# A change to a kernel

A Trainium2 kernel in raw Bass. Each change is traced through the code before it is run; then its result is given, and at the end why.

## The inputs

From the reference program:

~~~python
D_MODEL = 1024
BATCH = 1
SEQ = 256
DEPTH = 1
HEAD_DIM = 64
GDN_HEADS = 6
GDN_CONV = 4
GDN_CHUNK = 64
GDN_WIDTH = GDN_HEADS * HEAD_DIM
NSA_HEADS = 6
NSA_KV_HEADS = 2
NSA_GROUP = NSA_HEADS // NSA_KV_HEADS
NSA_WIDTH = NSA_HEADS * HEAD_DIM
NSA_KV_WIDTH = NSA_KV_HEADS * HEAD_DIM
CMP_LEN = 32
CMP_STRIDE = 16
CMP_HIDDEN = 256
SEL_BLOCK = 64
SEL_TOPK = 16
WINDOW = 512
Q_BLOCK = 128
FORCED_SCORE = 1e4
POOL_WINDOWS = (2, 4, 8, 16)
POOL_GROUP_DIM = 64
POOL_WIDTH = 4 * POOL_GROUP_DIM
D_MIX = GDN_WIDTH + NSA_WIDTH + POOL_WIDTH
IN_SPLITS = (3 * GDN_WIDTH, GDN_WIDTH, GDN_HEADS, GDN_HEADS, NSA_WIDTH, 6 * NSA_KV_WIDTH, 3 * NSA_HEADS, POOL_WIDTH)
D_IN = 3 * GDN_WIDTH + GDN_WIDTH + GDN_HEADS + GDN_HEADS + NSA_WIDTH + 6 * NSA_KV_WIDTH + 3 * NSA_HEADS + POOL_WIDTH
D_FF = 4 * D_MODEL
EPS = 1e-6
CHUNK = 64
FOX_HEADS = 8
FOX_HEAD_DIM = 64
FOX_WIDTH = FOX_HEADS * FOX_HEAD_DIM
DIFF_HEADS = 4
DIFF_HEAD_DIM = 64
DIFF_V_DIM = 2 * DIFF_HEAD_DIM
def setup_inputs(seed=0):
    out = dict(first_inputs(seed))
    for name, value in second_inputs(seed + 1).items():
        if name != "x":
            out[name + "_2"] = value
    return out
def setup_inputs(seed=0):
    import zlib
    import numpy as np
    out = dict(_drawn_inputs(seed))
    spreads = {}
    factors = {'norm_mix': 2.941,
     'gdn_norm': 5.953,
     'nsa_q_norm': 8.0,
     'nsa_k_norm': 8.0,
     'g_mix_2': 4.197,
     'lam_q1_2': 8.0,
     'lam_k1_2': 6.343,
     'lam_q2_2': 3.446,
     'lam_k2_2': 2.944,
     'g_subln_2': 4.478,
     'g_moe_2': 5.411,
     'b_group_2': 4.885,
     'b_expert_2': 6.787,
     'g_final_2': 5.639}
    for name, (base, spread) in spreads.items():
        noise = np.random.default_rng([zlib.crc32(name.encode()), seed]).standard_normal(out[name].shape)
        drawn = base * np.exp(spread * noise) if base else spread * noise
        out[name] = __import__('jax').numpy.asarray(drawn.astype(out[name].dtype))
    for name, factor in factors.items():
        out[name] = (out[name] * factor).astype(out[name].dtype)
    return out
~~~

## The kernel

This version passes the check below. Parts that the changes do not touch are left out, as marked.

~~~python
from contextlib import ExitStack
import numpy as np
# ... lines 3 to 8 stand in the diff
AX = mybir.AxisListType.X
P = 128
T = 256
NT = T // P
D = 1024
KD = D // P
# ... lines 15 to 17 left out
GH = 6
CHUNK = 64
NCH = T // CHUNK
GW = GH * HD
# ... lines 22 to 24 left out
NKV = 2
# ... lines 26 to 28 left out
CM = CMP_LEN * HD // P
POOLS = (2, 4, 8, 16)
FF = 4096
FT = FF // P
FOX = 8
DIF = 4
# ... lines 35 to 41 left out
CONSTS = {}
# ... lines 43 to 58 left out
        at, w = CONSTS[name]
# ... lines 60 to 95 left out
VEC = {}
# ... lines 97 to 99 left out
    VEC[_name] = (_at, _w)
    _at += _w
NVEC = _at
ROWS = {}
# ... lines 104 to 114 left out
GFIRST = {k: min(i for i, g in enumerate(GROUPS) if g[0] == k) for k in ("nsa", "fox", "dif")}
GLAST = {k: max(i for i, g in enumerate(GROUPS) if g[0] == k) + 1 for k in ("nsa", "fox", "dif")}
def attention_tasks(kind):
    first, last = GFIRST[kind], GLAST[kind]
# ... lines 119 to 125 left out
TASKS = [("vec",)]
# ... lines 127 to 148 left out
for _n in range(NCH):
    TASKS += [("wS", _n), ("qS", _n)]
    if _n < NCH - 1:
        TASKS.append(("kV", _n))
# ... lines 153 to 159 stand in the diff
TASKS += [("hT", 2, i) for i in range(4)]
# ... lines 161 to 166 left out
TASKS += [("foxY", i) for i in range(4)]
# ... lines 168 to 174 stand in the diff
BANKS = 8
WIN_COLS = [(0, 512), (512, 1024), (1024, 1536), (1536, 1932), (1932, 2444), (2444, 2700), (2700, 2974)]
WIN_LAST = [("qkv", 1), ("qkv", 3), ("z", 1), ("baq", 1), ("kv4", 1), ("kvw", 1), ("gu", 1)]
# ... lines 178 to 180 left out
UNITS = [(("win", i), WIN_LAST[i]) for i in range(7)]
# ... lines 182 to 185 left out
UNITS += [(("win2", i), W2_COLS[i][2]) for i in range(10)]
# ... lines 187 to 192 stand in the diff
        sems = {}
        def sb(name, shape, dt=F32):
            return ctx.enter_context(nc.sbuf_tensor(name, shape, dt))
        def sem(name):
            if name not in sems:
# ... lines 198 to 206 stand in the diff
        vT = sb("vT", [P, NVEC])
# ... lines 208 to 211 left out
        w_ff = sb("w_ff", [P, KD, FOX])
# ... lines 213 to 219 stand in the diff
            v = arena[:, at:at + n]
            if len(dims) == 2:
                v = v.rearrange("p (a b) -> p a b", b=dims[1])
            elif len(dims) == 3:
                v = v.rearrange("p (a b c) -> p a b c", b=dims[1], c=dims[2])
            elif len(dims) == 4:
                v = v.rearrange("p (a b c d) -> p a b c d", b=dims[1], c=dims[2], d=dims[3])
            return v
        used = [0]
        def tiny(*dims):
            n = int(np.prod(dims))
            at = used[0]
# ... lines 232 to 239 left out
        def const(name):
            at, w = CONSTS[name]
            return cst[:, at:at + w]
        def vec(name, i):
            return vT[:, VEC[name][0] + i:VEC[name][0] + i + 1]
        def row(name):
            at, w = ROWS[name]
# ... lines 247 to 253 left out
        alibi = bias_c[:, :].rearrange("p (h n) -> p h n", h=DIF)
# ... lines 255 to 260 stand in the diff
        nsa_qr = cut(6912, NT, NH * HD)
# ... lines 262 to 300 left out
        g_state = cut(14592, 3, P)
# ... lines 302 to 309 stand in the diff
        dqT = cut(11776, 2 * DIF, T)
        dkT = cut(13824, DIF, T)
        fv = cut(14848, NT, FOX * HD)
        dv = cut(15872, NT, 2 * DIF * HD)
# ... lines 314 to 318 left out
        oaT = cut(10752, 4, T)
# ... lines 320 to 325 stand in the diff
        act = cut(7168, 512)
# ... lines 327 to 348 left out
        ba, beta, g_log, g_t1, g_t2 = tiny(NT, 2 * GH), tiny(12), tiny(12), tiny(12), tiny(12)
# ... lines 350 to 362 left out
        def filled(eng, *task):
            eng.wait_ge(sem("psum_full"), TASK[task] + 1)
            return bank[TASK[task] % BANKS]
        def emptied(*task):
            return sem(f"bank_free{TASK[task] % BANKS}")
        def taken(eng, *task):
            eng.wait_ge(emptied(*task), TASK[task] // BANKS + 1)
        class Chain:
            def __init__(self, eng, name):
                self.eng, self.sem, self.n = eng, sem(name), 0
            def __call__(self, ins):
                self.n += 1
                ins.then_inc(self.sem, 1)
# ... lines 376 to 388 stand in the diff
                lo, hi = WIN_COLS[name[1]]
                return a["w_in"][0][:, lo:hi].rearrange("(k p) n -> p k n", p=P)
            if kind == "cmp1":
                return a["cmp_w1"][0, name[1]].rearrange("(k p) n -> p k n", p=P)
            if kind == "wout":
                return a["w_out"][0][:, name[1] * 512:(name[1] + 1) * 512].rearrange("(k p) n -> p k n", p=P)
            if kind == "w1":
                return a["w_ffn1"][0][:, name[1] * 512:(name[1] + 1) * 512].rearrange("(k p) n -> p k n", p=P)
            if kind == "w2":
                return a["w_ffn2"][0][name[1] * 512:(name[1] + 1) * 512, :].rearrange("(k p) n -> p k n", p=P)
            if kind == "win2":
                lo, hi = W2_COLS[name[1]][:2]
                return a["w_in_2"][0][:, lo:hi].rearrange("(k p) n -> p k n", p=P)
            if kind == "pa":
                return a["w_pa_2"][0].rearrange("(k p) n -> p k n", p=P)
            if kind == "pb":
                return a["w_pb_2"][0].rearrange("(k p) n -> p k n", p=P)
            return a["w_o_2"][0][:, name[1] * 512:(name[1] + 1) * 512].rearrange("(k p) n -> p k n", p=P)
# ... lines 407 to 413 stand in the diff
        block = ctx.enter_context(nc.Block())
        @block.sync
# ... lines 416 to 428 stand in the diff
                sp.dma_start(expert_view(k), src).then_inc(sem(f"landed{eslot[k]}"), 16)
# ... lines 430 to 437 stand in the diff
                    slot_free(k, it)
                    expert_unit(k, it)
            sp.wait_ge(sem("passes_known"), 1)
# ... lines 441 to 454 left out
        def _(pe):
# ... lines 456 to 463 left out
            def full(mm):
                mm.then_inc(sem("psum_full"), 1)
# ... lines 466 to 468 left out
            def turn_rows(stage):
                for i in range(4):
                    b = empty("hT", stage, i)
                    if i == 0:
                        pe.wait_ge(sem("xn_ready"), NT * (stage + 1))
# ... lines 474 to 478 left out
# ... lines 479 to 504 stand in the diff
            pe.wait_ge(sem("vrow_in"), 16 * len(VEC))
# ... lines 506 to 518 stand in the diff
# ... lines 519 to 743 left out
            for n in range(NCH):
                t, lo = n // 2, (n % 2) * CHUNK
# ... lines 746 to 774 left out
            for t in range(NT):
# ... lines 776 to 779 left out
# ... lines 780 to 803 stand in the diff
                                mm.then_inc(sem("w2_used"), 1)
            turn_rows(2)
# ... lines 806 to 828 stand in the diff
# ... lines 829 to 856 left out
# ... lines 857 to 871 stand in the diff
# ... lines 872 to 940 left out
        def _(dve):
            v = Chain(dve, "dve_own")
            TT, TS, STT, RED, CP = (nc.vector.tensor_tensor, nc.vector.tensor_scalar,
                                    nc.vector.scalar_tensor_tensor, nc.vector.tensor_reduce, nc.vector.tensor_copy)
            def normalize(stage):
                for t in range(NT):
# ... lines 947 to 950 left out
                    else:
                        v(ins)
                        v.own()
# ... lines 954 to 968 stand in the diff
                v.own()
                v(nc.vector.reciprocal(ap, ap))
            def add_to_x(*task):
# ... lines 972 to 974 left out
                TT(o, b[:, :], o, ALU.add).then_inc(emptied(*task), 1)
# ... lines 976 to 983 stand in the diff
                for s in range(1, CONV):
                    for j in range(n):
# ... lines 986 to 988 left out
                        if s == CONV - 1 and j == n - 1:
                            ins.then_inc(emptied("qkv", i), 1)
# ... lines 991 to 996 stand in the diff
            v.own()
            STT(g_t1, g_x, -1.0, g_x, ALU.mult, ALU.max).then_inc(sem("softplus_in"), 1)
# ... lines 999 to 1001 left out
            dve.wait_ge(sem("softplus_ln"), 1)
# ... lines 1003 to 1176 left out
            for lev in range(6):
                for bt in range(3):
                    u = slice(4 * bt, 4 * bt + 4)
                    b = filled(dve, "invP", lev, bt)[:, :].rearrange("p (u n) -> p u n", n=P)
                    TT(inv_p[:, u, :], b, over(invmask[:, lev, :], 4), ALU.mult).then_inc(emptied("invP", lev, bt), 1)
                for bt in range(3):
                    u = slice(4 * bt, 4 * bt + 4)
                    for name, m in ((("invQ", inv_d),) if lev < 5 else ()) + (("invR", inv_t),):
                        b = filled(dve, name, lev, bt)[:, :].rearrange("p (u n) -> p u n", n=P)
# ... lines 1186 to 1191 stand in the diff
                taken(dve, "u", t)
                TT(g_vn[r, t, :], g_u[r, t, :], b[r, 0:GW], ALU.subtract).then_inc(emptied("wS", n), 1)
# ... lines 1194 to 1217 left out
            v(TT(o12, o12, wide(go_rs, HD), ALU.mult))
# ... lines 1219 to 1232 stand in the diff
            for i in range(2):
# ... lines 1234 to 1237 left out
            v(STT(lam, lam_s[:, 1:2], -LAM0, lam_s[:, 0:1], ALU.add, ALU.subtract))
# ... lines 1239 to 1244 stand in the diff
            taken(dve, "ff")
            STT(f_t, f_x, -1.0, f_x, ALU.mult, ALU.max).then_inc(sem("softplus_in"), 1)
            dve.wait_ge(sem("softplus_ln"), 2)
            STT(f_log, f_x, 0.0, f_t, ALU.min, ALU.subtract).then_inc(sem("f_log_ready"), 1)
            def take_heads(name, dst, scale):
                dve.wait_ge(sem("zero_q"), 1)
                for i in range(2):
                    b = filled(dve, name, i)[:, :].rearrange("p (a b) -> p a b", b=T)
                    for hh in range(2):
                        r = slice(hh * HD, (hh + 1) * HD)
# ... lines 1255 to 1266 stand in the diff
                CP(dif_o[:, 4 * t:4 * t + 4, :].rearrange("p a b -> p (a b)"), filled(dve, "difO", t)[:, :])\
# ... lines 1268 to 1273 left out
            dve.wait_ge(sem("d_rs_ready"), 1)
# ... lines 1275 to 1298 stand in the diff
            TT(logit, b[:, 0:NT * W].rearrange("p (t n) -> p t n", t=NT), over(rows[:, at:at + W], NT), ALU.add)\
# ... lines 1300 to 1390 left out
        def _(act):
            c = Chain(act, "act_own")
            ACTV, CPY = nc.scalar.activation, ACT.Copy
            act.dma_start(cst[:, :], consts).then_inc(sem("const_in"), 16)
# ... lines 1395 to 1403 left out
                act.dma_start(vrow[at:at + w, :], src).then_inc(sem("vrow_in"), 16)
            for name, (at, w) in ROWS.items():
                src = {"a_log": a["a_log"][0], "dt_bias": a["dt_bias"][0], "gdn_norm": a["gdn_norm"][0],
# ... lines 1407 to 1418 left out
            at = 1536
# ... lines 1420 to 1425 left out
            def rms(stage, junk):
                for t in range(NT):
                    if 1 <= stage <= 3:
                        taken(act, ("mix", "ff2", "wo")[stage - 1], t, 1)
                    c(ACTV(junk[:, t, :], x_sb[:, t, :], ACT.Square, accum_out=ssx[:, stage, t:t + 1]))
# ... lines 1431 to 1453 stand in the diff
                    ins = ACTV(conv[:, f, :], b[:, j * T:(j + 1) * T], CPY, scale=vec("conv_w", (CONV - 1) * QF + f))
# ... lines 1455 to 1459 left out
            for t in range(NT):
                ACTV(z_silu[:, t, :], filled(act, "z", t)[:, 0:GW], ACT.Silu).then_inc(emptied("z", t), 1)
            for i in range(5):
                taken(act, "qkv", i)
                s = conv[:, 2 * i:2 * i + (2 if i < 4 else 1), :]
# ... lines 1465 to 1470 stand in the diff
                c(ACTV(beta[:, t * GH:(t + 1) * GH], b[:, 0:GH], ACT.Exp, scale=-1.0))
                if t == 1:
                    act.wait_ge(sem("rows_in"), 16 * len(ROWS))
                    ACTV(ealog, row("a_log"), ACT.Exp).then_inc(sem("small_exp"), 1)
                for j in range(NKV):
                    q = b[:, 2 * GH + j * NG * HD:2 * GH + (j + 1) * NG * HD].rearrange("p (g d) -> p g d", d=HD)
# ... lines 1477 to 1492 stand in the diff
                copy_out(nsa_v[:, t, 1, :], b[:, 2 * HD:4 * HD], "kvw", t)
            for t in range(NT):
                b = filled(act, "gu", t)
# ... lines 1496 to 1501 stand in the diff
# ... lines 1502 to 1523 left out
            def exps(g):
# ... lines 1525 to 1531 left out
                for i in range(n):
                    ins = ACTV(pr[:, i * W:(i + 1) * W], sc[:, i * W:(i + 1) * W], ACT.Exp,
                               bias=nmx[:, g % 2, i:i + 1], accum_out=esum[:, g % 2, i:i + 1])
# ... lines 1535 to 1556 left out
            last = b[:, 24:24 + NCH * GH].rearrange("p (n q two) -> p n q two", q=3, two=2)
# ... lines 1558 to 1568 left out
            def tile3(*task):
                return filled(act, *task)[:, 0:GW].rearrange("p (j n) -> p j n", n=P)
# ... lines 1571 to 1573 left out
            for t in range(NT):
                b = tile3("gT", "q", t)
                for hh in range(2):
                    r = slice(hh * HD, (hh + 1) * HD)
                    ins = ACTV(g_kbqT[r, hh::2, 1, t * P:(t + 1) * P], b[r, :, :], CPY)
# ... lines 1579 to 1584 stand in the diff
# ... lines 1585 to 1587 left out
# ... lines 1588 to 1637 stand in the diff
            ACTV(e21, e21, ACT.Exp).then_inc(sem("route_exp"), 1)
# ... lines 1639 to 1657 left out
        def _(pool):
            GT = nc.gpsimd.tensor_tensor
# ... lines 1660 to 1665 left out
            pool.wait_ge(sem("const_in"), 16)
# ... lines 1667 to 1671 left out
            GT(decay, decay, over(const("le_chunk"), 12), ALU.mult).then_inc(sem("decay_ready"), 1)
# ... lines 1673 to 1675 left out
# ... lines 1676 to 1682 stand in the diff
# ... lines 1683 to 1713 left out
~~~

## The check

Each version is built for the chip and then run in the instruction-level simulator with its race detector on. The run must end, and the outputs must be finite and agree with the reference within bounds. A version can fail by a data race, a semaphore race, a deadlock, NaN or inf, wrong values, a read of memory that it has not written, or a refusal by the build. The simulator fills memory that was never written with NaN and refuses most reads of bytes that still belong to an earlier tile.

## Change 1, to the kernel above

~~~diff
--- before.py
+++ after.py
@@ -3,6 +3,7 @@
 import concourse.bass as bass
 from concourse import mybir
 F32 = mybir.dt.float32
+F32R = mybir.dt.float32r
 I32 = mybir.dt.int32
 ALU = mybir.AluOpType
 ACT = mybir.ActivationFunctionType
@@ -153,7 +154,7 @@
     if _n % 2 == 1:
         TASKS.append(("o", _n // 2))
 TASKS += [("gdnY", t) for t in range(NT)]
-TASKS += [("mix", t, h) for t in range(NT) for h in range(2)]
+TASKS += [("mix", t, h) for h in range(2) for t in range(NT)]
 TASKS += [("hT", 1, i) for i in range(4)]
 TASKS += [("ff1", i) for i in range(FT // 2)]
 TASKS += [("ff2", t, h) for t in range(NT) for h in range(2)]
@@ -168,7 +169,7 @@
 TASKS += attention_tasks("dif")
 TASKS += [("difO", t) for t in range(NT)] + [("difT", t) for t in range(NT)]
 TASKS += [("pa", i) for i in range(4)] + [("pb", i) for i in range(4)]
-TASKS += [("wo", t, h) for t in range(NT) for h in range(2)]
+TASKS += [("wo", t, h) for h in range(2) for t in range(NT)]
 TASKS += [("hT", 3, i) for i in range(4)]
 TASKS += [("route",), ("rank",), ("count",)]
 TASK = {name: i for i, name in enumerate(TASKS)}
@@ -187,6 +188,10 @@
 UNITS += [(("pa",), ("pa", 3)), (("pb",), ("pb", 3))]
 UNITS += [(("wo2", h), ("wo", 1, h)) for h in range(2)]
 UNIT = {name: i for i, (name, _) in enumerate(UNITS)}
+SPLITS = [name for name, _ in UNITS if name[0] != "cmp1"]
+SPLIT = {name: i for i, name in enumerate(SPLITS)}
+PARTS = 4
+RAW = 2
 SLOTS = 6
 def mixer_block_kernel(nc, a, consts, band_c, alibi_c, out):
     with ExitStack() as ctx:
@@ -198,9 +203,18 @@
                 sems[name] = ctx.enter_context(nc.semaphore(name))
             return sems[name]
         bank = [ctx.enter_context(nc.psum_tensor(f"bank{i}", [P, 512], F32)) for i in range(BANKS)]
-        ring = sb("ring", [P, SLOTS, 4096])
+        twins = {}
+        def two_types(name, shape):
+            with nc.sbuf_tensor(name + "_r", shape, F32R) as twin:
+                twins[name] = twin
+            return sb(name, shape)
+        def rounded(ap):
+            return bass.AP(tensor=twins[ap.tensor.name], offset=ap.offset, ap=ap.ap)
+        def reread(ap):
+            return rounded(ap).bitcast(F32)
+        ring = two_types("ring", [P, SLOTS, 4096])
         x_sb = sb("x_sb", [P, NT, D])
-        yT = sb("yT", [P, KD, T])
+        yT = two_types("yT", [P, KD, T])
         cst = sb("cst", [P, NCONST])
         bias_c = sb("bias_c", [P, NBAND])
         vrow = sb("vrow", [NVEC, P])
@@ -213,7 +227,7 @@
         w_route = sb("w_route", [P, KD, NGRP + EXPERTS])
         passes = sb("passes", [1, 1], I32)
         AR = 19968
-        arena = sb("arena", [P, AR])
+        arena = two_types("arena", [P, AR])
         def cut(at, *dims):
             n = int(np.prod(dims))
             assert at + n <= AR
@@ -255,6 +269,8 @@
         invmask = const("invmask").rearrange("p (l n) -> p l n", l=6)
         xn = cut(0, NT, D)
         hT = cut(2048, KD, T)
+        hT_lo = [cut(15360, KD, T), yT[:, :, :], yT[:, :, :]]
+        y_lo = cut(16896, KD, T)
         conv = cut(4608, QF, T)
         z_silu = cut(19200, NT, GW)
         nsa_q = cut(6912, NT, NG * NKV, HD)
@@ -302,8 +318,11 @@
         g_upd = cut(14976, 3, P)
         g_osq = cut(15360, NT, GW)
         g_y = cut(16128, NT, GW)
-        ff_hT = cut(4608, FT, T)
-        ff_r = cut(12800, 2, 512)
+        ff_r = cut(0, 2, 512)
+        ff_main, ff_rest = cut(4096, FT - 2, T), cut(1024, 2, T)
+        ff_lo = cut(11776, FT, T)
+        def ff_hi(k, n=1):
+            return ff_main[:, k:k + n, :] if k < FT - 2 else ff_rest[:, k - FT + 2:k - FT + 2 + n, :]
         gates = cut(4608, 16, T)
         fqT = cut(8704, FOX, T)
         fkT = cut(10752, FOX // 2, T)
@@ -320,6 +339,8 @@
         obT = cut(13824, 4, T)
         dif_o = cut(16896, NT * DIF, 2 * HD)
         dif_sq = cut(17920, NT * DIF, 2 * HD)
+        oaT_lo, obT_lo = cut(8704, 4, T), cut(17920, 4, T)
+        y2_hi, y2_lo = cut(8704, KD, T), cut(11776, KD, T)
         mix_b = cut(14848, 2, 512)
         xg = cut(4608, 2, KD, P)
         act1 = cut(6656, 512)
@@ -376,13 +397,11 @@
             def own(self):
                 if self.n:
                     self.eng.wait_ge(self.sem, self.n)
-        def unit(name):
-            return ring[:, UNIT[name] % SLOTS, :]
         def landed(eng, name):
-            eng.wait_ge(sem(f"landed{UNIT[name] % SLOTS}"), 16 * (UNIT[name] // SLOTS + 1))
+            eng.wait_ge(sem(f"landed{UNIT[name] % RAW}"), 16 * (UNIT[name] // RAW + 1))
         NA = len(UNITS)
-        eslot = [(NA + k) % SLOTS for k in range(6)]
-        ebase = [len([u for u in range(NA) if u % SLOTS == s]) for s in eslot]
+        eslot = list(range(SLOTS))
+        ebase = [len([u for u in range(NA) if u % RAW == s]) if s < RAW else 0 for s in eslot]
         def unit_source(name):
             kind = name[0]
             if kind == "win":
@@ -407,7 +426,28 @@
         def unit_view(name):
             src = unit_source(name)
             k, n = src.shape[1], src.shape[2]
-            return unit(name)[:, 0:k * n].rearrange("p (k n) -> p k n", k=k)
+            return ring[:, UNIT[name] % RAW, 0:k * n].rearrange("p (k n) -> p k n", k=k)
+        def high_low(name):
+            src = unit_source(name)
+            k, n = src.shape[1], src.shape[2]
+            at = RAW + 2 * (SPLIT[name] % 2)
+            return [rounded(ring[:, at + i, 0:k * n].rearrange("p (k n) -> p k n", k=k)) for i in range(2)]
+        def split_step(name, q):
+            src = unit_source(name)
+            n = src.shape[1] * src.shape[2] // PARTS
+            at = RAW + 2 * (SPLIT[name] % 2)
+            cols = slice(q * n, (q + 1) * n)
+            return ring[:, UNIT[name] % RAW, cols], ring[:, at, cols], ring[:, at + 1, cols]
+        def split_free(eng, name):
+            s = SPLIT[name]
+            if s >= 2:
+                before, last = UNITS[UNIT[SPLITS[s - 2]]]
+                if last is None:
+                    eng.wait_ge(sem("w2_used"), before[1] + 1)
+                else:
+                    eng.wait_ge(sem("psum_full"), TASK[last] + 1)
+        def split_ready(eng, name):
+            eng.wait_ge(sem("lo_ready"), PARTS * (SPLIT[name] + 1))
         def expert_view(k):
             v = ring[:, eslot[k], :]
             return v.rearrange("p (k n) -> p k n", n=512 if k < 4 else D)
@@ -416,13 +456,16 @@
         def _(sp):
             sp.dma_start(x_sb[:, :, :], a["x"][0].rearrange("(t p) n -> p t n", p=P)).then_inc(sem("x_in"), 16)
             for u, (name, _) in enumerate(UNITS):
-                if u >= SLOTS:
-                    before, last = UNITS[u - SLOTS]
-                    if last is None:
-                        sp.wait_ge(sem("w2_used"), before[1] + 1)
+                if u == 0:
+                    sp.wait_ge(sem("const_in"), 16)
+                    sp.wait_ge(sem("vrow_in"), 16 * len(VEC))
+                if u >= RAW:
+                    before, last = UNITS[u - RAW]
+                    if before in SPLIT:
+                        split_ready(sp, before)
                     else:
                         sp.wait_ge(sem("psum_full"), TASK[last] + 1)
-                sp.dma_start(unit_view(name), unit_source(name)).then_inc(sem(f"landed{u % SLOTS}"), 16)
+                sp.dma_start(unit_view(name), unit_source(name)).then_inc(sem(f"landed{u % RAW}"), 16)
             def expert_unit(k, pair, shown=None):
                 w = a[("w1_2", "w3_2", "w2_2")[k // 2]][0]
                 src = w[pair * 2 + k % 2].rearrange("(k p) n -> p k n", p=P)
@@ -430,8 +473,11 @@
             def slot_free(k, it):
                 sp.wait_ge(sem(("h1_full", "h3_full", "y_full")[k // 2]), it * (1 if k < 4 else 2))
             for k in range(6):
-                before, last = UNITS[NA - SLOTS + k]
-                sp.wait_ge(sem("psum_full"), TASK[last] + 1)
+                if k < RAW:
+                    split_ready(sp, [name for name, _ in UNITS[-RAW:] if UNIT[name] % RAW == k][0])
+                else:
+                    last = [name for name in SPLITS[-2:] if SPLIT[name] % 2 == (k - RAW) // 2][0]
+                    sp.wait_ge(sem("psum_full"), TASK[UNITS[UNIT[last]][1]] + 1)
                 expert_unit(k, 0)
             with sp.Fori(1, PAIRS) as it:
                 for k in range(6):
@@ -479,26 +525,28 @@
             def hT_ready(stage):
                 for i in range(4):
                     taken(pe, "hT", stage, i)
-            def features(task, unit_name, cols, group, src=None, k_tiles=KD):
+            def features(task, unit_name, cols, group, src, k_tiles=KD):
                 b = empty(*task)
-                landed(pe, unit_name)
-                w = unit_view(unit_name)
-                src = hT if src is None else src
+                split_ready(pe, unit_name)
+                wh, wl = high_low(unit_name)
+                xh, xl = (rounded(s) for s in src)
                 for j in range(group):
-                    c = cols + j * P
+                    c = slice(cols + j * P, cols + (j + 1) * P)
                     for k in range(k_tiles):
-                        mm = pe.matmul(b[:, j * T:(j + 1) * T], w[:, k, c:c + P], src[:, k, :],
-                                       start=(k == 0), stop=(k == k_tiles - 1))
-                full(mm)
-            def tokens(task, unit_name, t, cols=0, width=None, src=None):
+                        for i, (w, x) in enumerate(((wl, xh), (wh, xh), (wh, xl))):
+                            mm = pe.matmul(b[:, j * T:(j + 1) * T], w[:, k, c], x[:, k, :],
+                                           start=(k == 0 and i == 0), stop=(k == k_tiles - 1 and i == 2))
+                full(mm)
+            def tokens(task, unit_name, t, src, cols=0, width=None):
                 b = empty(*task)
-                landed(pe, unit_name)
-                w = unit_view(unit_name)
-                width = w.shape[2] - cols if width is None else width
-                src = hT if src is None else src
+                split_ready(pe, unit_name)
+                wh, wl = high_low(unit_name)
+                width = wh.shape[2] - cols if width is None else width
+                xh, xl = (rounded(s) for s in src)
                 for k in range(KD):
-                    mm = pe.matmul(b[:, 0:width], src[:, k, t * P:(t + 1) * P], w[:, k, cols:cols + width],
-                                   start=(k == 0), stop=(k == KD - 1))
+                    for i, (w, x) in enumerate(((wh, xl), (wh, xh), (wl, xh))):
+                        mm = pe.matmul(b[:, 0:width], x[:, k, t * P:(t + 1) * P], w[:, k, cols:cols + width],
+                                       start=(k == 0 and i == 0), stop=(k == KD - 1 and i == 2))
                 full(mm)
             b = empty("vec")
             pe.wait_ge(sem("const_in"), 16)
@@ -506,13 +554,14 @@
             full(turn(b[:, 0:NVEC], vrow[:, :]))
             turn_rows(0)
             hT_ready(0)
+            h0 = (hT, hT_lo[0])
             for i in range(5):
-                features(("qkv", i), ("win", i // 2), (i % 2) * 2 * P, 2 if i < 4 else 1)
-            for t in range(NT):
-                tokens(("z", t), ("win", 2), t, P, GW)
+                features(("qkv", i), ("win", i // 2), (i % 2) * 2 * P, 2 if i < 4 else 1, h0)
+            for t in range(NT):
+                tokens(("z", t), ("win", 2), t, h0, P, GW)
             for s, u in (("baq", 3), ("kv4", 4), ("kvw", 5), ("gu", 6)):
                 for t in range(NT):
-                    tokens((s, t), ("win", u), t)
+                    tokens((s, t), ("win", u), t, h0)
             for t in range(NT):
                 taken(pe, "gu", t)
             pe.wait_ge(sem("band_in"), 16)
@@ -780,24 +829,27 @@
                 full(mm)
             for task in (("poolY", 0), ("poolY", 1), ("nsaY", 2), ("gdnY", 0), ("gdnY", 1)):
                 taken(pe, *task)
-            for t in range(NT):
-                for h in range(2):
-                    tokens(("mix", t, h), ("wout", h), t, src=yT)
+            pe.wait_ge(sem("y_split"), 2)
+            for h in range(2):
+                for t in range(NT):
+                    tokens(("mix", t, h), ("wout", h), t, (yT[:, :, :], y_lo))
             turn_rows(1)
             hT_ready(1)
             for i in range(FT // 2):
-                features(("ff1", i), ("w1", i // 2), (i % 2) * 2 * P, 2)
+                features(("ff1", i), ("w1", i // 2), (i % 2) * 2 * P, 2, (hT, hT_lo[1]))
             acc = [empty("ff2", t, h) for t in range(NT) for h in range(2)]
             for i in range(8):
-                landed(pe, ("w2", i))
+                split_ready(pe, ("w2", i))
                 pe.wait_ge(sem("ff_h_ready"), 2 * i + 2)
-                w = unit_view(("w2", i))
+                wh, wl = high_low(("w2", i))
                 for k in range(4):
+                    xh, xl = rounded(ff_hi(4 * i + k)[:, 0, :]), rounded(ff_lo[:, 4 * i + k, :])
                     for t in range(NT):
                         for h in range(2):
-                            mm = pe.matmul(acc[2 * t + h][:, :], ff_hT[:, 4 * i + k, t * P:(t + 1) * P],
-                                           w[:, k, h * 512:(h + 1) * 512],
-                                           start=(i == 0 and k == 0), stop=(i == 7 and k == 3))
+                            for j, (w, x) in enumerate(((wh, xl), (wh, xh), (wl, xh))):
+                                mm = pe.matmul(acc[2 * t + h][:, :], x[:, t * P:(t + 1) * P],
+                                               w[:, k, h * 512:(h + 1) * 512],
+                                               start=(i == 0 and k == 0 and j == 0), stop=(i == 7 and k == 3 and j == 2))
                             if i == 7 and k == 3:
                                 full(mm)
                             elif k == 3 and t == 1 and h == 1:
@@ -806,23 +858,25 @@
             hT_ready(2)
             b = empty("ff")
             pe.wait_ge(sem("w_ff_in"), 16)
+            h2 = (hT, hT_lo[2])
             for t in range(NT):
                 for k in range(KD):
-                    mm = pe.matmul(b[:, t * FOX:(t + 1) * FOX], hT[:, k, t * P:(t + 1) * P], w_ff[:, k, :],
-                                   start=(k == 0), stop=(k == KD - 1))
+                    for x in h2:
+                        mm = pe.matmul(b[:, t * FOX:(t + 1) * FOX], reread(x[:, k, t * P:(t + 1) * P]), w_ff[:, k, :],
+                                       start=(k == 0 and x is hT), stop=(k == KD - 1 and x is not hT))
             full(mm)
             for s, u in (("fq", 0), ("fk", 1)):
                 for i in range(2):
-                    features((s, i), ("win2", u), i * 2 * P, 2)
-            for t in range(NT):
-                tokens(("fv", t), ("win2", 2), t)
+                    features((s, i), ("win2", u), i * 2 * P, 2, h2)
+            for t in range(NT):
+                tokens(("fv", t), ("win2", 2), t, h2)
             for s, u in (("dq", 3), ("dk", 4)):
                 for i in range(2):
-                    features((s, i), ("win2", u), i * 2 * P, 2)
-            for t in range(NT):
-                tokens(("dv", t), ("win2", 5), t)
+                    features((s, i), ("win2", u), i * 2 * P, 2, h2)
+            for t in range(NT):
+                tokens(("dv", t), ("win2", 5), t, h2)
             for i in range(8):
-                features(("gate", i), ("win2", 6 + i // 2), (i % 2) * 2 * P, 2)
+                features(("gate", i), ("win2", 6 + i // 2), (i % 2) * 2 * P, 2, h2)
             for task in [(s, i) for s in ("fq", "fk", "fv", "dq", "dk", "dv") for i in range(2)]:
                 taken(pe, *task)
             pe.wait_ge(sem("f_cols_ready"), NT)
@@ -857,15 +911,15 @@
             for i in range(4):
                 taken(pe, "foxY", i)
             for i in range(4):
-                features(("pa", i), ("pa",), i * 2 * P, 2, oaT, 4)
+                features(("pa", i), ("pa",), i * 2 * P, 2, (oaT, oaT_lo), 4)
             for t in range(NT):
                 taken(pe, "difT", t)
             for i in range(4):
-                features(("pb", i), ("pb",), i * 2 * P, 2, obT, 4)
-            pe.wait_ge(sem("yT2_ready"), 4)
-            for t in range(NT):
-                for h in range(2):
-                    tokens(("wo", t, h), ("wo2", h), t, src=yT)
+                features(("pb", i), ("pb",), i * 2 * P, 2, (obT, obT_lo), 4)
+            pe.wait_ge(sem("y2_lo_ready"), 4)
+            for h in range(2):
+                for t in range(NT):
+                    tokens(("wo", t, h), ("wo2", h), t, (y2_hi, y2_lo))
             turn_rows(3)
             hT_ready(3)
             b = empty("route")
@@ -954,15 +1008,26 @@
                         dve.wait_ge(sem("g_moe_in"), 16)
                         TT(xn[:, t, :], xn[:, t, :], bias_c[:, 0:D], ALU.mult).then_inc(sem("xn_ready"), 1)
             def take_hT(stage, name):
+                for i in range(4):
+                    b = filled(dve, "hT", stage, i)
+                    dve.wait_ge(sem("hT_hi_ready"), 4 * stage + i + 1)
+                    for j in range(2):
+                        k = 2 * i + j
+                        ins = STT(rounded(hT_lo[stage][:, k, :]), b[:, j * T:(j + 1) * T], vec(name, k),
+                                  reread(hT[:, k, :]), ALU.mult, ALU.subtract)
+                        v(ins) if j == 0 else ins.then_inc(emptied("hT", stage, i), 1)
+            def take_rows():
                 for i in (0, 2):
-                    b = filled(dve, "hT", stage, i)
-                    if name is None:
-                        CP(hT[:, 2 * i:2 * i + 2, :], b[:, :].rearrange("p (a b) -> p a b", b=T))\
-                            .then_inc(emptied("hT", stage, i), 1)
-                        continue
-                    v(TS(hT[:, 2 * i, :], b[:, 0:T], vec(name, 2 * i), None, ALU.mult))
-                    TS(hT[:, 2 * i + 1, :], b[:, T:2 * T], vec(name, 2 * i + 1), None, ALU.mult)\
-                        .then_inc(emptied("hT", stage, i), 1)
+                    b = filled(dve, "hT", 3, i)
+                    CP(hT[:, 2 * i:2 * i + 2, :], b[:, :].rearrange("p (a b) -> p a b", b=T))\
+                        .then_inc(emptied("hT", 3, i), 1)
+            def split(*name, steps=range(PARTS)):
+                for q in steps:
+                    w, hi, lo = split_step(name, q)
+                    dve.wait_ge(sem("hi_ready"), PARTS * SPLIT[name] + q + 1)
+                    TT(rounded(lo), w, reread(hi), ALU.subtract).then_inc(sem("lo_ready"), 1)
+            def low(dst, b, hi, *task):
+                TT(rounded(dst), b, reread(hi), ALU.subtract).then_inc(emptied(*task), 1)
             def sigmoid_end(ap, count):
                 dve.wait_ge(sem("small_exp"), count)
                 v(TS(ap, ap, 1.0, None, ALU.add))
@@ -976,8 +1041,12 @@
             CP(vT[:, :], filled(dve, "vec")[:, 0:NVEC]).then_inc(emptied("vec"), 1)
             taken(dve, "vec")
             normalize(0)
+            split("win", 0)
             take_hT(0, "norm_mix")
+            split("win", 1)
             for i in range(5):
+                if i in (2, 4):
+                    split("win", i // 2 + 1)
                 b = filled(dve, "qkv", i)
                 dve.wait_ge(sem("tap_ready"), i + 1)
                 n = 2 if i < 4 else 1
@@ -991,6 +1060,8 @@
                         else:
                             v(ins)
                     v.own()
+            for i in (4, 5, 6):
+                split("win", i)
             taken(dve, "baq", 1)
             dve.wait_ge(sem("rows_in"), 16 * len(ROWS))
             v(TT(g_x.rearrange("p (t h) -> p t h", t=NT), ba[:, :, GH:], over(row("dt_bias"), NT), ALU.add))
@@ -1186,6 +1257,8 @@
                         if lev == 0:
                             dve.wait_ge(sem("inv_start"), 2)
                         TT(m[:, u, :], m[:, u, :], b, ALU.subtract).then_inc(emptied(name, lev, bt), 1)
+                if lev < 4:
+                    split("wout", lev // 2, steps=range(2 * (lev % 2), 2 * (lev % 2) + 2))
             for n in range(NCH):
                 t, r = n // 2, slice((n % 2) * CHUNK, (n % 2 + 1) * CHUNK)
                 b = filled(dve, "wS", n)
@@ -1219,14 +1292,29 @@
             v.own()
             TT(y12, y12, o12, ALU.mult).then_inc(sem("gdn_y_ready"), 1)
             for t in range(NT):
-                for h in range(2):
+                dve.wait_ge(sem("gdn_hi_ready"), t + 1)
+                b = filled(dve, "gdnY", t)[:, 0:GW].rearrange("p (j n) -> p j n", n=P)
+                low(y_lo[:, 0:3, t * P:(t + 1) * P], b, yT[:, 0:3, t * P:(t + 1) * P], "gdnY", t)
+            for h in range(2):
+                for t in range(NT):
                     add_to_x("mix", t, h)
+                if h == 0:
+                    split("w1", 0)
             normalize(1)
             take_hT(1, "norm_ffn")
+            split("w1", 1)
             for i in range(FT // 2):
-                taken(dve, "ff1", i)
+                if i % 2 == 0 and i > 0:
+                    split(*(("w1", i // 2 + 1) if i < 14 else ("w2", 0)))
+                dve.wait_ge(sem("ff_hi_ready"), i + 1)
                 r = ff_r[:, i % 2, :].rearrange("p (a b) -> p a b", b=T)
-                TT(ff_hT[:, 2 * i:2 * i + 2, :], r, r, ALU.mult).then_inc(sem("ff_h_ready"), 1)
+                v(TT(r, r, r, ALU.mult))
+                v.own()
+                TT(rounded(ff_lo[:, 2 * i:2 * i + 2, :]), r, reread(ff_hi(2 * i, 2)), ALU.subtract)\
+                    .then_inc(sem("ff_h_ready"), 1)
+            for i in range(1, 8):
+                split("w2", i)
+            split("win2", 0)
             for t in range(NT):
                 for h in range(2):
                     add_to_x("ff2", t, h)
@@ -1239,6 +1327,7 @@
             v(TS(row("g_subln"), row("g_subln"), 1.0 - LAM0, None, ALU.mult))
             normalize(2)
             take_hT(2, "g_mix")
+            split("win2", 1)
             b = filled(dve, "ff")
             TT(f_x, b[:, 0:NT * FOX].rearrange("p (t h) -> p t h", t=NT), over(row("b_fgate"), NT), ALU.add)\
                 .then_inc(emptied("ff"), 1)
@@ -1255,12 +1344,24 @@
                         ins = TS(dst[r, 4 * i + hh:4 * i + hh + 3:2, :], b[r, :, :], scale, None, ALU.mult)
                         v(ins) if hh == 0 else ins.then_inc(emptied(name, i), 1)
             take_heads("fq", fqT, HD ** -0.5)
+            split("win2", 2)
+            split("win2", 3)
             for t in range(NT):
                 CP(fv[:, t, :], filled(dve, "fv", t)[:, :]).then_inc(emptied("fv", t), 1)
+            split("win2", 4)
             take_heads("dq", dqT, HD ** -0.5)
+            split("win2", 5)
+            split("win2", 6)
             for t in range(NT):
                 CP(dv[:, t, :], filled(dve, "dv", t)[:, :]).then_inc(emptied("dv", t), 1)
+            for i in (7, 8, 9):
+                split("win2", i)
+            split("pa")
+            split("pb")
             attention("fox")
+            for i in range(4):
+                dve.wait_ge(sem("oa_hi_ready"), i + 1)
+                low(oaT_lo[:, i, :], filled(dve, "foxY", i)[:, 0:T], oaT[:, i, :], "foxY", i)
             dve.wait_ge(sem("alibi_in"), 16)
             attention("dif")
             for t in range(NT):
@@ -1275,24 +1376,38 @@
             v(TT(dif_o, dif_o, wide(d_rs, 2 * HD), ALU.mult))
             v.own()
             TT(dif_o, dif_o, over(row("g_subln"), NT * DIF), ALU.mult).then_inc(sem("dif_o_ready"), 1)
+            for t in range(NT):
+                dve.wait_ge(sem("ob_hi_ready"), t + 1)
+                low(obT_lo[:, :, t * P:(t + 1) * P], filled(dve, "difT", t)[:, :].rearrange("p (j n) -> p j n", n=P),
+                    obT[:, :, t * P:(t + 1) * P], "difT", t)
             for i in range(8):
                 taken(dve, "gate", i)
             for i in range(4):
                 b = filled(dve, "pa", i)[:, :].rearrange("p (a b) -> p a b", b=T)
                 TT(yT[:, 2 * i:2 * i + 2, :], gates[:, 2 * i:2 * i + 2, :], b, ALU.mult).then_inc(emptied("pa", i), 1)
+            split("wo2", 0)
+            def y2_low(i):
+                dve.wait_ge(sem("y2_hi_ready"), i + 1)
+                TT(rounded(y2_lo[:, 2 * i:2 * i + 2, :]), yT[:, 2 * i:2 * i + 2, :],
+                   reread(y2_hi[:, 2 * i:2 * i + 2, :]), ALU.subtract).then_inc(sem("y2_lo_ready"), 1)
             for i in range(4):
                 b = filled(dve, "pb", i)[:, :].rearrange("p (a b) -> p a b", b=T)
+                if i >= 2:
+                    dve.wait_ge(sem("yT2_ready"), i - 1)
                 m = mix_b[:, i % 2, :].rearrange("p (a b) -> p a b", b=T)
                 TT(m, gates[:, 8 + 2 * i:10 + 2 * i, :], b, ALU.mult).then_inc(emptied("pb", i), 1)
                 taken(dve, "pb", i)
                 y = yT[:, 2 * i:2 * i + 2, :]
                 TT(y, y, m, ALU.add).then_inc(sem("yT2_ready"), 1)
-                dve.wait_ge(sem("yT2_ready"), i + 1)
-            for t in range(NT):
-                for h in range(2):
+                if i > 0:
+                    y2_low(i - 1)
+            y2_low(3)
+            split("wo2", 1)
+            for h in range(2):
+                for t in range(NT):
                     add_to_x("wo", t, h)
             normalize(3)
-            take_hT(3, None)
+            take_rows()
             b = filled(dve, "route")
             W = NGRP + EXPERTS
             at = ROWS["b_group"][0]
@@ -1431,23 +1546,34 @@
                     c.own()
                     rms_reciprocal(c, ssx[:, stage, t:t + 1], rsx[:, stage, t:t + 1], D, "rms_ready")
             def take_hT(stage, name):
+                for i in range(4):
+                    b = filled(act, "hT", stage, i)
+                    for j in range(2):
+                        k = 2 * i + j
+                        ins = ACTV(rounded(hT[:, k, :]), b[:, j * T:(j + 1) * T], CPY, scale=vec(name, k))
+                        c(ins) if j == 0 else ins.then_inc(sem("hT_hi_ready"), 1)
+            def take_rows():
                 for i in (1, 3):
-                    b = filled(act, "hT", stage, i)
-                    if name is None:
-                        ACTV(hT[:, 2 * i:2 * i + 2, :], b[:, :].rearrange("p (a b) -> p a b", b=T), CPY)\
-                            .then_inc(emptied("hT", stage, i), 1)
-                        continue
-                    c(ACTV(hT[:, 2 * i, :], b[:, 0:T], CPY, scale=vec(name, 2 * i)))
-                    ACTV(hT[:, 2 * i + 1, :], b[:, T:2 * T], CPY, scale=vec(name, 2 * i + 1))\
-                        .then_inc(emptied("hT", stage, i), 1)
+                    copy_out(hT[:, 2 * i:2 * i + 2, :], filled(act, "hT", 3, i)[:, :].rearrange("p (a b) -> p a b", b=T),
+                             "hT", 3, i)
+            def split(*name, steps=range(PARTS)):
+                landed(act, name)
+                split_free(act, name)
+                for q in steps:
+                    w, hi, lo = split_step(name, q)
+                    ACTV(rounded(hi), w, CPY).then_inc(sem("hi_ready"), 1)
             def copy_out(dst, src, *task):
                 ACTV(dst, src, CPY).then_inc(emptied(*task), 1)
             act.preload_act_table_set("natural_log_exp_and_others")
             act.wait_ge(sem("x_in"), 16)
             rms(0, xn)
+            split("win", 0)
             taken(act, "vec")
             take_hT(0, "norm_mix")
+            split("win", 1)
             for i in range(5):
+                if i in (2, 4):
+                    split("win", i // 2 + 1)
                 b = filled(act, "qkv", i)
                 for j in range(2 if i < 4 else 1):
                     f = 2 * i + j
@@ -1465,6 +1591,7 @@
                 ins = ACTV(s, s, ACT.Silu)
                 c(ins) if i < 4 else ins.then_inc(sem("conv_ready"), 1)
             act.preload_act_table_set("natural_log_exp_and_others")
+            split("win", 4)
             for t in range(NT):
                 b = filled(act, "baq", t)
                 c(ACTV(ba[:, t, :], b[:, 0:2 * GH], CPY))
@@ -1477,16 +1604,14 @@
                     o = nsa_qr[:, t, :].rearrange("p (g j d) -> p j g d", j=NKV, d=HD)[:, j, :, :]
                     ins = ACTV(o, q, CPY)
                     c(ins) if j == 0 else ins.then_inc(emptied("baq", t), 1)
-            act.wait_ge(sem("softplus_in"), 1)
-            c(ACTV(g_t1, g_t1, ACT.Exp, scale=-1.0))
-            c.own()
-            ACTV(g_t2, g_t1, ACT.Ln, bias=1.0).then_inc(sem("softplus_ln"), 1)
+            split("win", 5)
             for t in range(NT):
                 b = filled(act, "kv4", t)
                 for i in range(2):
                     c(ACTV(cmp_in[:, t, :, i * HD:(i + 1) * HD], b[:, 0:4 * HD].rearrange("p (a d) -> p a d", d=HD), CPY))
                 c(ACTV(nsa_kr[:, t, 0, :], b[:, 4 * HD:6 * HD], CPY))
                 copy_out(nsa_v[:, t, 0, :], b[:, 6 * HD:8 * HD], "kv4", t)
+            split("win", 6)
             for t in range(NT):
                 b = filled(act, "kvw", t)
                 c(ACTV(nsa_kr[:, t, 1, :], b[:, 0:2 * HD], CPY))
@@ -1496,6 +1621,10 @@
                 ins = ACTV(nsa_gate[:, t, :], b[:, 0:3 * NH], ACT.Exp, scale=-1.0)
                 c(ins) if t == 0 else ins.then_inc(sem("small_exp"), 1)
                 copy_out(pool_in[:, t, :], b[:, 3 * NH:3 * NH + T], "gu", t)
+            act.wait_ge(sem("softplus_in"), 1)
+            c(ACTV(g_t1, g_t1, ACT.Exp, scale=-1.0))
+            c.own()
+            ACTV(g_t2, g_t1, ACT.Ln, bias=1.0).then_inc(sem("softplus_ln"), 1)
             act.wait_ge(sem("n_ss_ready"), 1)
             rms_reciprocal(c, n_ss[:, 0:20], n_rs[:, 0:20], HD, "n_rs_ready")
             act.wait_ge(sem("zero_nsa"), 1)
@@ -1579,6 +1708,8 @@
                     c(ins) if hh == 0 else ins.then_inc(emptied("gT", "q", t), 1)
             for t in range(NT):
                 copy_out(g_qdT[:, :, t * P:(t + 1) * P], tile3("gT", "qd", t), "gT", "qd", t)
+            for h in range(2):
+                split("wout", h)
             for t in range(NT):
                 copy_out(g_u[:, t, :], filled(act, "u", t)[:, 0:GW], "u", t)
                 copy_out(g_wT[:, :, t * P:(t + 1) * P], tile3("wT", t), "wT", t)
@@ -1588,50 +1719,76 @@
             act.wait_ge(sem("go_ss_ready"), 1)
             rms_reciprocal(c, go_ss, go_rs, HD, "go_rs_ready")
             for t in range(NT):
-                copy_out(yT[:, 0:3, t * P:(t + 1) * P], tile3("gdnY", t), "gdnY", t)
+                ACTV(rounded(yT[:, 0:3, t * P:(t + 1) * P]), tile3("gdnY", t), CPY)\
+                    .then_inc(sem("gdn_hi_ready"), 1)
+            split("w1", 0)
             rms(1, xn)
             take_hT(1, "norm_ffn")
+            split("w1", 1)
             for i in range(FT // 2):
+                if i % 2 == 0 and i > 0:
+                    split(*(("w1", i // 2 + 1) if i < 14 else ("w2", 0)))
                 b = filled(act, "ff1", i)
                 if i >= 2:
                     act.wait_ge(sem("ff_h_ready"), i - 1)
-                ACTV(ff_r[:, i % 2, :], b[:, :], ACT.Relu).then_inc(emptied("ff1", i), 1)
+                r = ff_r[:, i % 2, :]
+                ACTV(r, b[:, :], ACT.Relu).then_inc(emptied("ff1", i), 1)
+                taken(act, "ff1", i)
+                ACTV(rounded(ff_hi(2 * i, 2)), r.rearrange("p (a b) -> p a b", b=T), ACT.Square)\
+                    .then_inc(sem("ff_hi_ready"), 1)
+            for i in range(1, 8):
+                split("w2", i)
+            split("win2", 0)
             filled(act, "poolT", 1)
             act.dma_start(bias_c[:, :], alibi_c).then_inc(sem("alibi_in"), 16)
             act.wait_ge(sem("lam_in"), 1)
             ACTV(lam_s, lam_s, ACT.Exp).then_inc(sem("lam_exp"), 1)
             rms(2, xn)
             take_hT(2, "g_mix")
+            split("win2", 1)
             act.wait_ge(sem("softplus_in"), 2)
             c(ACTV(f_t, f_t, ACT.Exp, scale=-1.0))
             c.own()
             ACTV(f_t, f_t, ACT.Ln, bias=1.0).then_inc(sem("softplus_ln"), 1)
-            for s, dst in (("fk", fkT), ("dk", dkT)):
+            for s, dst, ahead in (("fk", fkT, (2,)), ("dk", dkT, (3, 4, 5))):
+                for i in ahead:
+                    split("win2", i)
                 for i in range(2):
                     copy_out(dst[:, 2 * i:2 * i + 2, :], filled(act, s, i)[:, :].rearrange("p (a b) -> p a b", b=T), s, i)
             act.preload_act_table(ACT.Sigmoid)
             for i in range(8):
+                if i % 2 == 0:
+                    if i == 0:
+                        split("win2", 6)
+                    split(*(("win2", 7 + i // 2) if i < 6 else ("pa",)))
                 b = filled(act, "gate", i)
                 c(ACTV(gates[:, 2 * i, :], b[:, 0:T], ACT.Sigmoid, bias=vec("b_gate", 2 * i)))
                 ACTV(gates[:, 2 * i + 1, :], b[:, T:2 * T], ACT.Sigmoid, bias=vec("b_gate", 2 * i + 1))\
                     .then_inc(emptied("gate", i), 1)
             act.preload_act_table_set("natural_log_exp_and_others")
+            split("pb")
             attention("fox")
             for i in range(4):
-                copy_out(oaT[:, i, :], filled(act, "foxY", i)[:, 0:T], "foxY", i)
+                ACTV(rounded(oaT[:, i, :]), filled(act, "foxY", i)[:, 0:T], CPY).then_inc(sem("oa_hi_ready"), 1)
             attention("dif")
             taken(act, "scores", len(GROUPS) - 1)
             act.dma_start(bias_c[:, 0:D], a["g_moe_2"][0].partition_broadcast(P)).then_inc(sem("g_moe_in"), 16)
             act.wait_ge(sem("d_ss_ready"), 1)
             rms_reciprocal(c, d_ss, d_rs, 2 * HD, "d_rs_ready")
             for t in range(NT):
-                copy_out(obT[:, :, t * P:(t + 1) * P], filled(act, "difT", t)[:, :].rearrange("p (j n) -> p j n", n=P),
-                         "difT", t)
+                ACTV(rounded(obT[:, :, t * P:(t + 1) * P]),
+                     filled(act, "difT", t)[:, :].rearrange("p (j n) -> p j n", n=P), CPY).then_inc(sem("ob_hi_ready"), 1)
+            split("wo2", 0)
+            for i in range(4):
+                act.wait_ge(sem("yT2_ready"), i + 1)
+                ACTV(rounded(y2_hi[:, 2 * i:2 * i + 2, :]), yT[:, 2 * i:2 * i + 2, :], CPY)\
+                    .then_inc(sem("y2_hi_ready"), 1)
+            split("wo2", 1)
             rms(3, xn)
             filled(act, "wo", 1, 1)
             fg = yT[:, 0:D // T, :].rearrange("p a b -> p (a b)")
             act.dma_start(fg, a["g_final_2"].partition_broadcast(P)).then_inc(sem("final_g_in"), 16)
-            take_hT(3, None)
+            take_rows()
             act.wait_ge(sem("group_in"), 1)
             ACTV(gtmp, gtmp, ACT.Exp).then_inc(sem("route_exp"), 1)
             act.wait_ge(sem("second_in"), 1)
@@ -1676,7 +1833,16 @@
             taken(pool, "gc")
             GT(g_qd, g_q, wide(e_gc, HD), ALU.mult)
             GT(g_kd, g_k, wide(e_rest, HD), ALU.mult).then_inc(sem("g_pool_ready"), 1)
-            filled(pool, "kk", GH - 1)
+            for i in range(GH):
+                taken(pool, "kk", i)
+            for task in (("nsaY", 0), ("nsaY", 1), ("nsaY", 2), ("poolY", 0), ("poolY", 1)):
+                taken(pool, *task)
+            y, lo = yT[:, 3:KD, :], y_lo[:, 3:KD, :]
+            nc.gpsimd.tensor_copy(rounded(lo), y).then_inc(sem("y_high"), 1)
+            pool.wait_ge(sem("y_high"), 1)
+            GT(rounded(lo), y, reread(lo), ALU.subtract).then_inc(sem("y_split"), 1)
+            pool.wait_ge(sem("y_split"), 1)
+            nc.gpsimd.tensor_copy(rounded(y), y).then_inc(sem("y_split"), 1)
             nc.gpsimd.memset(g_state, 0.0).then_inc(sem("state_ready"), 1)
             filled(pool, "ff2", 1, 1)
             nc.gpsimd.memset(fqT, 0.0)
~~~

### Trace

1. Hunks in diff order.
- `F32R` is defined.
- The `mix` and `wo` tasks become h-major.
- `SPLITS`, `SPLIT`, `PARTS = 4`, `RAW = 2` are added.
- `two_types` gives `ring`, `yT`, `arena` a float32r twin; `rounded` and `reread` address it.
- New arena cuts: `hT_lo`, `y_lo`, `ff_r`, `ff_main`, `ff_rest`, `ff_lo`, `oaT_lo`, `obT_lo`, `y2_hi`, `y2_lo`.
- Ring: slots 0-1 raw, 2-5 two hi/lo pairs; `landed0/1`, `eslot`, `ebase`, `lo_ready`.
- SP waits two units back; expert slots get new waits.
- PE: three float32r matmuls per k; waits on `y_split`, `y2_lo_ready`.
- DVE: `take_hT`, `split`, `low`, `y2_low`; it now frees `hT`, `gdnY`, `foxY`, `difT` banks.
- ACT: `split`, high parts, the softplus block moved behind `gu`.
- Pool: splits `yT[:, 3:KD, :]` into `y_lo`.

2. Twins. The twin's `with` closes before `sb(name, shape)`, so the twin is meant to share its address and add no space. Allocator placement and treatment of a freed handle are not in the printed lines; the Trainium skill does not say. The same holds for DVE, ACT and Pool writing float32r. The Trainium skill, page "DMA: Bandwidth & Descriptors", states that a float32r DMA destination always casts and needs GpSimd; SP writes `unit_view`, the F32 name, so that rule is met.

3. Split handshake. ACT: `landed`, `split_free`, then 4 increments of `hi_ready`. DVE waits `PARTS * SPLIT + q + 1`. SP reloads raw slot u%2 after `lo_ready >= 4*(s+1)`, which follows both readers. One DMA per `landed` semaphore is in flight. For s=2, `split_free` waits on `psum_full` of the last task of s=0, `("qkv", 1)`. Part sizes: 396, 256, 274 columns times 8, over 4, give 792, 512, 548, all whole. Both engines split in the order win0-6, wout0-1, w1 0-7, w2 0-7, win2 0-9, pa, pb, wo2 0-1, so counts match provided `UNITS` has that order (lines 178-185 partly left out).

4. PSUM. ACT and DVE both read each `hT` bank. DVE reads bank i after `hT_hi_ready >= 4*stage+i+1`, raised by ACT's last read of it, while ACT moves to another bank. The Trainium skill, page "PSUM — Partial Sum Buffer", states that two readers on one bank and quadrant collide; this wait separates them. `gdn_hi_ready`, `oa_hi_ready`, `ob_hi_ready` do the same. Each bank still gets one `emptied` increment. Only `k == 0 and i == 0` starts a group; column group j=1 starts after j=0 has finished.

5. Deadlock in layer one, start? ACT's win2 split at i=2 needs qkv1, which needs win0 only. Win3 at i=4 needs qkv3 (win1). DVE splits win4-6 before `taken(dve, "baq", 1)`. ACT win4 needs z1 (win2); baq needs win3, split inside the qkv loop; win5 needs baq1; kv4 needs DVE's win4; win6 needs kv4 1. ACT takes baq before win5. The softplus move keeps ACT from blocking before win6. No cycle in the printed lines.

6. `wout`. Raw slots pass through both `cmp1` units, freed by `psum_full` of tasks whose position is left out. DVE splits wout inside `lev` 0-3; ACT's split follows the `gT` copies, ahead of `u`. No printed line makes those depend on a later inverse level.

7. `mix` order. `split("w1", 0)` waits for wout0's last task, presumably `("mix", 1, 0)`, now second in h-major order. DVE: two `add_to_x`, split w1 0, two more. ACT `rms(1)` takes `("mix", t, 1)`, freed after `("mix", t, 0)` on the same engine. `wo` is alike, and `("wo", 1, 1)` stays last.

8. FFN loop. i=2: ACT splits w1 2, needing ff1 1 filled and w1 0 lows. i=12 splits w1 7; i=14 splits w2 0, needing ff1 13 (w1 6, split at i=10). After the loop w2 1 needs ff1 15; w2 2 needs `w2_used >= 1`; win2 0 needs `w2_used >= 7`, and i=0..6 give 7. `acc` banks need ff1 8-11 freed by ACT's Relu, which do not wait on w2. `ff_r` slot i%2: Relu, `taken`, Square, `ff_hi_ready`, DVE squares in place, `v.own()`, low part, `ff_h_ready`; Relu i+2 waits `ff_h_ready >= i+1`. Ordered.

9. FFN space. `ff_r` 0-1024 and `ff_rest` 1024-1536 lie in `xn`, consumed by the `hT` transposes before ff1 fills. `ff_main` is 4096 + 30*256 = 11776; `ff_lo` ends at 11776 + 8192 = 19968 = `AR`, legal. `ff_lo` covers `y_lo`, whose PE reads precede ff1. `rms(2, xn)` follows `taken("ff2", t, 1)`. `hT_lo[1]` is `yT`, written after mix filled.

10. Second layer. Does ACT's early win2 3-5 block? Win2 3 needs fk1, win2 4 needs fv1, win2 5 needs dq1. DVE: fq, split 2, 3, fv, 4, dq, 5, 6. Banks: ff, fq0-1, fk0-1, fv0-1, dq0, then dq1 reuses ff's bank, dk0-1 those of fq; all freed earlier. dv reuses fk banks, freed by ACT before win2 3. ACT win2 6 needs dk1; win2 7 needs dv1; DVE frees dv after split 6. Gate0-1 reuse fv banks. `pa` needs gate 5, `pb` gate 7; both are fed by lows already made. `f_log` precedes these on DVE, with ACT's Ln before win2 2.

11. Late buffers. `oaT_lo` 8704-9728 overwrites `fqT` after foxY fills. `obT_lo` 17920-18944 overwrites `dif_sq` after `d_rs_ready`. `y2_hi` 8704-10752 is written after `yT2_ready`, behind all pa matmuls; `y2_lo` 11776-13824 ends where `obT` starts. `mix_b` reuse waits `yT2_ready >= i-1`. `y = yT` read after `taken(dve, "pb", i)`, a later DVE completion than the pa writes. `fg` lands in `yT` after wo 1,1 filled, behind `y2_lo_ready >= 4`.

12. Pool block. Copy to `lo`, wait, in-place subtract, wait, in-place rounding of `y`; `y_split` reaches 2 from Pool alone. ACT's writers of `yT[:, 3:]` are taken first, and so are DVE's. `y_lo` is 16896-18944; its earlier GDN tenants are in lines left out, with `taken(pool, "kk", i)` the printed guard. `hT_lo[0]` at 15360-17408 overlaps `g_osq`, `g_y`, written much later; earlier tenants are left out. `state_ready` now also needs nsaY and poolY, which PE's order must place before `wS`; unseen.

13. Experts. `ebase` counts raw landings for slots 0-1, zero for fresh `landed2-5`. Slots 0-1 wait for the wo2 lows, slots 2-5 for the last wo task of their pair.

14. Values. hi·hi + lo·hi + hi·lo drops only lo·lo; `ff` sums hi and lo against fp32 `w_ff`. Routing stays fp32.

15. No printed line yields a fault. Open risks, by when met: the build's handling of the freed twin and float32r writes, then Pool's write of `y_lo` over unseen tenants, closed as printed by `taken(pool, "kk", i)`. The forecast is a pass.

Verdict before the run: it passes the check (chance of passing: 57 in 100).

### Result

The version passed the check.

## Why change 1 passed

A near version read memory that it had not written, or went out of bounds:

~~~text
RuntimeError: Attempt to read data for sbuf tensor ring (id: 7) accessed memory that's potentially conflicting with
  - ring_r (line 208, 
~~~

From that version to this one (the hunks that bear on the fault; 5 others are left out):

~~~diff
--- before.py
+++ after.py
@@ -211,4 +211,6 @@
         def rounded(ap):
             return bass.AP(tensor=twins[ap.tensor.name], offset=ap.offset, ap=ap.ap)
+        def reread(ap):
+            return rounded(ap).bitcast(F32)
         ring = two_types("ring", [P, SLOTS, 4096])
         x_sb = sb("x_sb", [P, NT, D])
@@ -1024,7 +1026,7 @@
                     w, hi, lo = split_step(name, q)
                     dve.wait_ge(sem("hi_ready"), PARTS * SPLIT[name] + q + 1)
-                    TT(rounded(lo), w, hi, ALU.subtract).then_inc(sem("lo_ready"), 1)
+                    TT(rounded(lo), w, reread(hi), ALU.subtract).then_inc(sem("lo_ready"), 1)
             def low(dst, b, hi, *task):
-                TT(rounded(dst), b, hi, ALU.subtract).then_inc(emptied(*task), 1)
+                TT(rounded(dst), b, reread(hi), ALU.subtract).then_inc(emptied(*task), 1)
             def sigmoid_end(ap, count):
                 dve.wait_ge(sem("small_exp"), count)
~~~

The weakest place is the pair of names over one set of bytes. `two_types` gives `ring` a twin `ring_r`, and ACT's `split` writes the high part through it: `ACTV(rounded(hi), w, CPY)`. The deciding rule comes from the check and the message: most reads under one tensor name of bytes last written under the other are refused.

In the near version DVE's `split` ran `TT(rounded(lo), w, hi, ALU.subtract)`, so `hi` was read as `ring` after being written as `ring_r`. The message names exactly those two tensors. The instruction is not printed. It is likely `split("win", 0)`, DVE's first split, which reads slot `RAW + 2 * (0 % 2)` = 2 ahead of `take_hT(0, "norm_mix")`. The wait on `hi_ready` stood in both versions, so ordering was not the fault.

This version reads `reread(hi)`, which is `rounded(ap).bitcast(F32)`: the twin's name with an fp32 view. `w` needs no such step, because SP writes slots 0-1 through `unit_view` under `ring`. `high_low` hands PE the `rounded` views of slots 2-5, the name under which ACT and DVE wrote them. `low` carries the same `reread(hi)`.

Whether the near version's read would differ on a chip is not run, and this pass settles nothing about float32r writes there.

The trace in hindsight. Step 4 is too wide in one sentence: ACT and DVE both read each `hT` bank only in stages 0 to 2, while in stage 3 `take_rows` gives tasks 0 and 2 to DVE and 1 and 3 to ACT, which cannot collide either. The forecast rested on steps 3 to 11, whose semaphore counts, banks and arena ranges recount correctly. The risk that the near run shows was missed: step 1 lists `reread`, but no step matches the name that writes `hi` with the name that reads it, and step 15 ranks build handling of the twin first.

The result settles, for the build and simulator, the freed twin and float32r writes (step 2), `y_lo` over unseen tenants, and the later `state_ready` (step 12). Left-out lines carried the `UNITS` order (3), the `cmp1` tasks (6), wout0's last task (7), the `w1` last tasks (8), the task order and `W2_COLS` (10), and "ACT's writers of `yT[:, 3:]`" (12).

To carry over. When a change lays a second tensor name over the same SBUF bytes to get another dtype, list for every read of those bytes the name under which they were last written. The simulator refused a read under `ring` of bytes written under `ring_r` although a semaphore ordered the two.
